# A change to a kernel

A Trainium2 kernel in raw Bass. Each change is traced through the code before it is run; then its result is given, and at the end why.

## The inputs

From the reference program:

~~~python
D_MODEL = 1024
BATCH = 1
SEQ = 1024
DEPTH = 1
DEC_BATCH = 1
DEC_SEQ = 32
PAST_LEN = 128
CHUNK = 64
HEAD_DIM = 64
D_CONV = D_MODEL // 2
CONV_W = 3
SWA_HEADS = 8
SWA_KV = 2
WINDOW = 128
DSA_HEADS = 8
DSA_KV = 2
TOPK_MAX = 256
IDX_HEADS = 4
IDX_DIM = 64
QBLK = 128
D_FF = 2816
FFN_CONV_W = 3
EPS = 1e-6
NEG = -1e30
SCALE = HEAD_DIM ** -0.5
IDX_SCALE = IDX_DIM ** -0.5
SPLIT_SIZES = [D_CONV, D_CONV, D_CONV,
               SWA_HEADS * HEAD_DIM, SWA_KV * HEAD_DIM, SWA_KV * HEAD_DIM,
               DSA_HEADS * HEAD_DIM, DSA_KV * HEAD_DIM, DSA_KV * HEAD_DIM,
               IDX_HEADS * IDX_DIM, IDX_DIM, IDX_HEADS,
               D_MODEL, D_MODEL, D_MODEL]
SPLIT_POINTS = [int(v) for v in np.cumsum(SPLIT_SIZES)[:-1]]
P_IN = int(sum(SPLIT_SIZES))
kernel_name = 'hybrid_streaming_encoder_step'
_drawn_inputs = setup_inputs
def setup_inputs(seed: int = 0) -> dict:
    key = jax.random.key(seed)
    ks = jax.random.split(key, 24)
    def nrm(k, shape, scale):
        return jax.random.normal(k, shape, jnp.float32) * scale
    swa_cache = min(WINDOW, PAST_LEN)
    return {
        'x_prompt': nrm(ks[0], (BATCH, SEQ, D_MODEL), 1.0),
        'x_sample': nrm(ks[1], (DEC_BATCH, DEC_SEQ, D_MODEL), 1.0),
        'state_conv_a': nrm(ks[2], (DEPTH, DEC_BATCH, CONV_W - 1, D_CONV), 0.5),
        'cache_swa_k': nrm(ks[3], (DEPTH, DEC_BATCH, swa_cache, SWA_KV, HEAD_DIM), 1.0),
        'cache_swa_v': nrm(ks[4], (DEPTH, DEC_BATCH, swa_cache, SWA_KV, HEAD_DIM), 1.0),
        'cache_dsa_k': nrm(ks[5], (DEPTH, DEC_BATCH, PAST_LEN, DSA_KV, HEAD_DIM), 1.0),
        'cache_dsa_v': nrm(ks[6], (DEPTH, DEC_BATCH, PAST_LEN, DSA_KV, HEAD_DIM), 1.0),
        'cache_idx_k': nrm(ks[7], (DEPTH, DEC_BATCH, PAST_LEN, IDX_DIM), 1.0),
        'state_ffn_conv': nrm(ks[8], (DEPTH, DEC_BATCH, FFN_CONV_W - 1, D_FF), 1.0),
        'norm_mix': 1.0 + nrm(ks[9], (DEPTH, D_MODEL), 0.1),
        'w_in': nrm(ks[10], (DEPTH, D_MODEL, P_IN), D_MODEL ** -0.5),
        'conv_a': nrm(ks[11], (DEPTH, CONV_W, D_CONV), 0.5),
        'w_a_out': nrm(ks[12], (DEPTH, D_CONV, D_MODEL), D_CONV ** -0.5),
        'attn_sinks': nrm(ks[13], (DEPTH, SWA_HEADS), 0.5),
        'w_swa_o': nrm(ks[14], (DEPTH, SWA_HEADS * HEAD_DIM, D_MODEL), (SWA_HEADS * HEAD_DIM) ** -0.5),
        'w_dsa_o': nrm(ks[15], (DEPTH, DSA_HEADS * HEAD_DIM, D_MODEL), (DSA_HEADS * HEAD_DIM) ** -0.5),
        'w_out': nrm(ks[16], (DEPTH, D_MODEL, D_MODEL), D_MODEL ** -0.5),
        'norm_ffn': 1.0 + nrm(ks[17], (DEPTH, D_MODEL), 0.1),
        'w_gate': nrm(ks[18], (DEPTH, D_MODEL, D_FF), D_MODEL ** -0.5),
        'w_up': nrm(ks[19], (DEPTH, D_MODEL, D_FF), D_MODEL ** -0.5),
        'conv_ffn': nrm(ks[20], (DEPTH, FFN_CONV_W, D_FF), 0.5),
        'w_down': nrm(ks[21], (DEPTH, D_FF, D_MODEL), D_FF ** -0.5),
        'norm_final': 1.0 + nrm(ks[22], (D_MODEL,), 0.1),
    }
def setup_inputs(seed=0):
    import zlib
    import numpy as np
    out = dict(_drawn_inputs(seed))
    spreads = {}
    factors = {'attn_sinks': 45.146}
    for name, (base, spread) in spreads.items():
        noise = np.random.default_rng([zlib.crc32(name.encode()), seed]).standard_normal(out[name].shape)
        drawn = base * np.exp(spread * noise) if base else spread * noise
        out[name] = __import__('jax').numpy.asarray(drawn.astype(out[name].dtype))
    for name, factor in factors.items():
        out[name] = (out[name] * factor).astype(out[name].dtype)
    return out
~~~

## The kernel

This version passes the check below. Parts that the changes do not touch are left out, as marked.

~~~python
from contextlib import ExitStack, contextmanager
import concourse.bass as bass
from concourse import mybir
ALU = mybir.AluOpType
ACT = mybir.ActivationFunctionType
F32 = mybir.dt.float32
F32R = mybir.dt.float32r
BF16 = mybir.dt.bfloat16
P = 128
D = 1024
KT = D // P
SEQ, DEC = 1024, 32
# ... lines 13 to 16 left out
NT = SEQ // P
D_CONV = 512
CT = D_CONV // P
HD = 64
NH, NKV = 8, 2
NJ = NH // NKV
PAST = 128
CHUNK = 64
TOPK, TOPK_S = 256, (PAST + DEC) // 4
# ... lines 26 to 41 left out
J_B = J_GA + KT + 2
J_WG = J_B + NJ + 2
J_GB = J_WG + KT - 2
J_C = J_GB + 2 * KT
# ... lines 46 to 71 left out
SEL = [i for i in range(NT) if (i + 1) * P > TOPK]
# ... lines 73 to 94 left out
    for y, count in enumerate(steps):
# ... lines 96 to 105 left out
        last = place == places[-1]
# ... lines 107 to 124 left out
UNITS = KT // 2
STEPS_W = 1 + NT * NKV * 2
EARLY_UNITS = (UNITS, UNITS - 1)
# ... lines 128 to 147 left out
    def wait(self, mark=None):
# ... lines 149 to 157 left out
def build(nc, ins, outs):
    with ExitStack() as ctx:
# ... lines 160 to 191 left out
        O_SUM = place("attn_sum", [P, NJ, TOK], F32, 30)
# ... lines 193 to 243 left out
        U = place("conv_in", [P, TOK + 4], F32, 42, 2 * 4256)
# ... lines 245 to 262 left out
        QS = place("sample_q", [P, P], F32, 38, 32768 + 640)
        wbase = 42 * UNIT + 4 * 4256
        RAW = place("w_raw", [P, 2, KT, P], F32, 0, wbase)
        WHI = place("w_hi", [P, 2, KT, P], F32R, 0, wbase + 8192)
        WLO = place("w_lo", [P, 2, KT, P], F32R, 0, wbase + 16384)
        WIN = place("w_raw_in_lo", [P, 2, KT, P], F32, 0, wbase + 16384)
# ... lines 269 to 341 left out
        PS = ctx.enter_context(nc.psum_tensor("ps", [P, 8, BANK], F32))
# ... lines 343 to 370 left out
        o_part, o_sum, o_hi, o_lo = sem("o_part"), sem("o_sum"), sem("o_hi"), sem("o_lo")
# ... lines 372 to 409 left out
        def piece_at(buf, j, p):
            return buf[:, j, p * PIECE:(p + 1) * PIECE]
# ... lines 412 to 426 left out
        def halves(ap):
# ... lines 428 to 492 left out
        Y_ORDER = list(Y_BY)
# ... lines 494 to 505 left out
        def tile_at(buf, j):
            return buf[:, bass.ds(j, 1), :].rearrange("p a (b n) -> p (a b) n", b=NB)
        def pairs(kind, first):
            x, q, o = first
            out = []
            window = kind == "window"
            for i in (NT, *range(NT)) if window else (NT, *TILES):
                sample = i == NT
                for g in range(1 if sample else NKV):
                    for half in range(1 if sample else 2):
                        if sample:
                            n, first_block, blocks = PAST + DEC, 0, 2
                            mask = None if window else MASK_S[:, :]
                            sinks, negative = SINK_S[:, :], NEG_SINK[:, NH:NH + NKV]
                        else:
                            first_block = max(i - 1, 0) if window else 0
                            blocks = i + 1 - first_block
                            n = blocks * P
                            if window and i > 0:
                                mask = MASKW[:, :]
                            elif n <= TOPK:
# ... lines 527 to 529 left out
                            head = g * NJ + 2 * half
                            sinks, negative = SINK[:, head:head + 2], NEG_SINK[:, head:head + 2]
                        size = 1 if sample else 2
                        chunks = [list(range(a, min(a + size, blocks))) for a in range(0, blocks, size)]
                        out.append(dict(x=x, i=i, g=g, half=half, sample=sample, window=window, n=n,
                                        first=first_block, chunks=chunks, q=q, mask=mask, sinks=sinks, negative=negative, ub=x % 3,
                                        o=o, last=sample or half == 1))
                        x += 1
                        q += len(chunks)
                        o += sample or half == 1
            return out, (x, q, o)
        WINDOW, _next = pairs("window", (0, 0, 0))
        SPARSE, _next = pairs("sparse", _next)
        for kind in (WINDOW, SPARSE):
            for r, pair in enumerate(kind):
                if pair["window"]:
                    pair["at"], pair["ahead"] = (0, 11904 // 4, 14016 // 4)[r % 3], 2
                elif r < 1 + 2 * NKV * TILES.index(5):
                    pair["at"], pair["ahead"] = (0, 10240 // 4, 5120 // 4)[r % 3], 2
                else:
                    pair["at"], pair["ahead"] = 8192 // 4 * ((r + 1) % 2), 1
                former = kind[max(r - (3 if pair["ahead"] == 2 else 2), 0)]
                pair["free"] = former["q"] + len(former["chunks"]) if r >= 3 else 0
        def front(ps, y):
            found = [p for z, p in enumerate(ps) if z - p["ahead"] == y]
            return found[0] if found else None
        def probs_of(pair, h):
            a = pair["at"] + h * (pair["n"] + (2 if pair["window"] else 0))
# ... lines 558 to 561 left out
        def scores_of(pair, h):
            if pair["window"]:
                return PS[:, 2 * h, 0:pair["n"]]
            return PS[:, 2 * h:2 * h + 2, :].rearrange("p b n -> p (b n)")[:, 0:pair["n"]]
        def sums_bank(pair, g):
            return 6 + g if pair["window"] else 3 if pair["sample"] and g == 1 else 7
        def value_parts(a, b, high):
            parts = V_PARTS[:, a:b, :].rearrange("p t (q d) -> p t q d", d=HD)
            return parts[:, :, 0:4:3, :] if high else parts[:, :, 1:3, :]
        def attn_rows(buf, pair, g):
            n = DEC if pair["sample"] else P
            return buf[HD * g:HD * (g + 1), :, pair["i"] * P:pair["i"] * P + n]
        def attn_bank(pair, g, rows_of_group):
            r, n = HD * rows_of_group, DEC if pair["sample"] else P
            return PS[r:r + HD, sums_bank(pair, g), 0:NJ * n].rearrange("p (j t) -> p j t", j=NJ)
        def parts_before(pair):
            return pair["o"] if pair["window"] else pair["o"] - 1
        def head_bank(k, h):
            return PS[HD * h:HD * (h + 1), NB * k:NB * k + NB, 0:PIECE]
        def groups_of(pair):
            return range(NKV) if pair["sample"] else [pair["g"]]
        X_BATCHES = [(0, 2), (2, 4), (4, 6), (6, NT + 1)]
        R_IDX_C, R_IDX_W, R_IDX_K = 0, 1, 2
        R_B_C, R_B_V = 5, 7
        R_C_C, R_C_V = 10, 14
# ... lines 587 to 596 left out
        def _(sp):
# ... lines 598 to 634 left out
            def gate_loads(n0, gate, split):
                free_slot(n0, 0, 0)
                load(0, plain(0, columns(w_in, C_G + gate * D), to=WIN))
                sp.wait_ge(s_done, 2 * len(WINDOW))
                free(n0, 0, 1)
                load(1, split(0))
                with sp.Fori(1, KT) as j:
# ... lines 642 to 644 left out
                    load(1, split(j))
            def head_rows(w):
                return lambda j: [(RAW[HD * g:HD * (g + 1), 1, 0:NJ, :], w[g, :, :, bass.ds(j * P, P)])
                                  for g in range(NKV)]
            def attention_loads(n0, q, kv):
# ... lines 650 to 652 left out
                with sp.Fori(0, NJ // 2) as i:
                    for k in range(2):
                        free_slot(n0 + 2, i, k)
                        load(k, plain(k, w_in[:, :, bass.ds(i * (2 * P) + (q + k * P), P)], to=WIN))
# ... lines 657 to 666 left out
            with sp.Fori(0, len(LATE_GATES) // 2) as i:
                for k in range(2):
                    free_slot(J_WG, i, k)
                    load(k, plain(k, w_in[:, :, bass.ds(i * (2 * P) + (C_G + (LATE_GATES[0] + k) * P), P)], to=WIN))
# ... lines 671 to 677 left out
            load(0, plain(0, columns(w_in, C_G + 2 * D), to=WIN))
            for r in range(NB):
                with sp.Fori(1 if r == 0 else 0, KT // 2) as i:
                    for k in range(2):
# ... lines 682 to 684 left out
                        sp.dma_start(WIN[:, k, 0:KT // 2, :], w_in[:, 0:KT // 2, at]).then_inc(raw_half[k], 16)
                        free_slot(J_SG + KT * r, i, k)
                        load(k, [(WIN[:, k, a:a + quarter, :], w_in[:, a:a + quarter, at])
                                 for a in (KT // 2, KT // 2 + quarter)])
            sp.wait_ge(s_done, 2 * (len(WINDOW) + len(SPARSE)))
            for m, j in enumerate(SPARSE_ORDER):
                n = J_BC + m
                free(0, n // 2, n % 2)
                load(n % 2, [(RAW[HD * g:HD * (g + 1), n % 2, 0:NJ, :], w_c[g, :, :, j * P:(j + 1) * P])
# ... lines 694 to 735 left out
            def load_halved(g, t):
# ... lines 737 to 739 left out
                elif last > 0:
# ... lines 741 to 815 left out
            for i in Y_ORDER:
                eng, count = y_count(i)
                sp.wait_ge(y_ready[eng], count)
# ... lines 819 to 822 left out
        def _(pool):
# ... lines 824 to 836 left out
            def split(n0, i, k, raw=RAW, tiles=KT):
                pool.wait_ge(hi_ready, n0 + 2 * i + k)
                nc.gpsimd.tensor_tensor(WLO[:, k, 0:tiles, :], raw[:, k, 0:tiles, :], WHI[:, k, 0:tiles, :].bitcast(F32),
                                        ALU.subtract).then_inc(lo_ready, 1)
# ... lines 841 to 1033 left out
            for f in range(1, FT):
# ... lines 1035 to 1043 left out
                gate, sample = U[:, 2 + HALF:2 + SEQ], U[:, SEQ + 4:TOK + 4]
                nc.gpsimd.tensor_tensor(gate, gate, T3[:, HALF:SEQ], ALU.mult)
                nc.gpsimd.tensor_tensor(sample, sample, T3[:, SEQ:TOK], ALU.mult).then_inc(conv_ready, 1)
# ... lines 1047 to 1065 left out
        def _(pe):
# ... lines 1067 to 1083 left out
            def transpose(out, in_, s=None):
# ... lines 1085 to 1087 left out
                if s is not None:
                    last.then_inc(s, 1)
            pe.wait_ge(const_ready, 2)
            def first_unit(b, kind):
# ... lines 1092 to 1097 left out
                elif kind == "lh":
# ... lines 1099 to 1168 left out
            def gates(n0, hi, lo, ready, count):
                with pe.Fori(0, KT) as j:
                    project(n0, j, 0, H_HI, H_LO)
                    pe.wait_ge(ready, count)
# ... lines 1173 to 1178 left out
            def late_gates():
                for q in range(len(LATE_GATES) * NB):
                    w, p = q // NB, q % NB
                    if p == 0:
                        pe.wait_ge(lo_ready, J_WG + w)
                    if q >= 2:
                        pe.wait_ge(gate_out, 1 + q - 1)
                    for t in range(KT):
                        for wt, x in ((WHI, H_HI), (WHI, H_LO), (WLO, H_HI)):
                            last = nc.tensor.matmul(piece_bank(q), wt[:, w % 2, t, :], piece_at(x, t, p),
                                                    start=t == 0 and wt is WHI and x is H_HI,
                                                    stop=t == KT - 1 and wt is WLO)
# ... lines 1191 to 1194 left out
            def sparse_gates():
                for n in range(J_SG, J_BC):
                    a, b = ROUNDS[(n - J_SG) // KT]
                    q = n - J_SG
                    if q < 1:
                        pe.wait_ge(lo_ready, n)
                    else:
                        pe.wait_ge(lo_half, q)
                    if n > J_SG:
                        pe.wait_ge(taken[(n - 1) % 2], evicted(n - 1))
                    for t in range(KT):
                        if t == KT // 2 and q >= 1:
                            pe.wait_ge(lo_ready, n)
                        for wt, x in ((WHI, H_HI), (WHI, H_LO), (WLO, H_HI)):
                            last = nc.tensor.matmul(PS[:, 6, 0:b - a], wt[:, n % 2, t, :], x[:, t, a:b],
                                                    start=t == 0 and wt is WHI and x is H_HI,
                                                    stop=t == KT - 1 and wt is WLO)
                        if t == KT // 2 - 1:
                            last.then_inc(half_done, 1)
                        if t == KT - 1:
                            last.then_inc(job_done, 1)
                        yield
            late, sparse = late_gates(), sparse_gates()
            def fill(units):
                for _ in range(units):
                    next(late)
# ... lines 1221 to 1229 left out
            def attention_jobs(n0, side, r_c, k_tiles):
# ... lines 1231 to 1248 left out
                if side == 1:
                    fill(EARLY_UNITS[0])
# ... lines 1251 to 1253 left out
            def qk(pair):
                x, n = pair["x"], pair["n"]
                if x >= 1:
                    pe.wait_ge(masked, 2 * x)
                if pair["sample"]:
                    pe.wait_ge(staged, 5 if pair["window"] else 7)
                    for h in range(2):
                        rows = slice(HD * h, HD * (h + 1))
                        nc.tensor.matmul(scores_of(pair, h), QS[rows, :], KS[rows, :],
                                         start=True, stop=True).then_inc(s_done, 1)
                    return
                m, at, k0 = 2 * pair["g"] + pair["half"], pair["i"] * P, pair["first"] * P
                k_hi, k_lo = K_HI[pair["g"]], K_LO[pair["g"]]
                if pair["i"] == 0:
                    pe.wait_ge(taken[m % 2], evicted((J_B if pair["window"] else J_C) + 2 + m))
                if n <= BANK:
                    for h in range(2):
                        for k in (k_hi, k_lo):
                            last = nc.tensor.matmul(scores_of(pair, h), Q_PARTS[h][:, m, at:at + P], k[:, k0:k0 + n],
                                                    start=k is k_hi, stop=k is k_lo)
                        last.then_inc(s_done, 1)
                    return
                blocks = [(a, min(a + BANK, n)) for a in range(0, n, BANK)]
                for a, b in blocks:
                    for h in range(2):
                        nc.tensor.matmul(scores_of(pair, h)[:, a:b], Q_PARTS[h][:, m, at:at + P],
                                         k_hi[:, k0 + a:k0 + b], start=True, stop=False)
                for a, b in blocks:
                    for h in range(2):
                        rows = slice(HD * h, HD * (h + 1))
                        last = nc.tensor.matmul(scores_of(pair, h)[:, a:b], Q_PARTS[h][rows, m, at:at + P],
                                                k_lo[rows, k0 + a:k0 + b], start=False, stop=True)
                        if b == n:
                            last.then_inc(s_done, 1)
            def pt(pair, c):
# ... lines 1289 to 1294 left out
                for at, b in enumerate(pair["chunks"][c]):
                    rows = DEC if pair["sample"] and b == 1 else P
                    for h in range(2):
                        last = h == 1 and b == pair["chunks"][c][-1]
                        transpose(PS[0:rows, 4 + q % 2, (2 * at + h) * P:(2 * at + h + 1) * P],
                                  probs_of(pair, h)[:, b * P:b * P + rows], pt_done if last else None)
            def pv(pair, c):
                q, g = pair["q"] + c, pair["g"]
                pe.wait_ge(pt_hi, q + 1)
                pe.wait_ge(pt_lo, q + 1)
                if c == 0 and pair["half"] == 0:
                    before = pair["o"] - (1 if pair["sample"] or (pair["i"], g) == (0, 0) or not pair["window"] else 2)
                    if before >= 0:
                        pe.wait_ge(o_sum, before + 1)
                blocks = len(pair["chunks"]) * (1 if pair["sample"] else 2)
                for at, b in enumerate(pair["chunks"][c]):
                    if pair["sample"]:
                        v, rows = (VC[:, :], P) if b == 0 else (VS[0:DEC, :], DEC)
                        for h in range(NKV):
                            last = nc.tensor.matmul(PS[:, sums_bank(pair, h), 0:P], v, PT_S[0:rows, q % 2, h * P:(h + 1) * P],
# ... lines 1315 to 1318 left out
                    for p in (PT_HI, PT_LO):
                        last = nc.tensor.matmul(PS[:, sums_bank(pair, g),
                                                   2 * P * pair["half"]:2 * P * (pair["half"] + 1)],
                                                V_PARTS[:, key, g * P:(g + 1) * P],
                                                p[:, q % 2, 2 * P * at:2 * P * (at + 1)],
                                                start=b == 0 and p is PT_HI, stop=end and p is PT_LO)
                last.then_inc(pv_done, 1)
            def attend_window(ps):
                for pair in ps[0:2]:
                    qk(pair)
                pe.wait_ge(taken[1], evicted(J_B + NJ + 1))
                fill(EARLY_UNITS[1])
                for y, pair in enumerate(ps):
                    units = units_before(y + 1) - units_before(y)
                    if y + 2 < len(ps):
                        qk(ps[y + 2])
                    pt(pair, 0)
                    fill(units)
                    if y > 0:
# ... lines 1338 to 1344 left out
            def attend_sparse(ps):
                for pair in ps[0:2]:
                    qk(pair)
                fill_sparse(-1, 1)
                pe.wait_ge(taken[1], evicted(J_C + NJ + 1))
                for y, pair in enumerate(ps):
                    late = y + 2 < len(ps) and ps[y + 2]["ahead"] == 1
                    if y + 2 < len(ps) and not late:
                        qk(ps[y + 2])
                    for c in range(len(pair["chunks"])):
# ... lines 1355 to 1358 left out
                        elif y > 0:
                            pv(ps[y - 1], len(ps[y - 1]["chunks"]) - 1)
                    if late:
                        qk(ps[y + 2])
# ... lines 1363 to 1371 left out
            attend_sparse(SPARSE)
# ... lines 1373 to 1387 left out
            def out_product(m, q, hi, lo, first=False, mix=None):
# ... lines 1389 to 1392 left out
                for t in range(KH):
                    for w, x in ((WO_HI[q], hi), (WO_HI[q], lo), (WO_LO[q], hi)):
                        for b in range(2):
                            last = nc.tensor.matmul(
                                PS[:, 2 * pair + b, 0:QP], w[:, t * P:(t + 1) * P], x(t, b * QP, (b + 1) * QP),
                                start=first and t == 0 and w is WO_HI[q] and x is hi,
                                stop=t == KH - 1 and w is WO_LO[q], skip_group_check=not first)
# ... lines 1400 to 1405 left out
            for m in OUT_PAIRS:
                if m == 1:
                    pe.wait_ge(taken[0], evicted(J_WO))
                elif m == 3:
# ... lines 1410 to 1448 left out
            def product(f, q, pair, first, hi, lo, columns=slice(0, HALF), tile=0, ready=None):
                pe.wait_ge(q_lo_ready, products_before(f) + q + 1)
                for t in range(KH):
                    if f == 1 and ready is not None:
                        pe.wait_ge(ready, KH + t + 1)
                    for w, x in ((WQ_HI[q], hi), (WQ_HI[q], lo), (WQ_LO[q], hi)):
                        for b in range(2):
                            a = columns.start + b * QP
                            last = nc.tensor.matmul(
                                PS[:, 2 * pair + b, 0:QP], w[:, t * P:(t + 1) * P], x[:, tile + t, a:a + QP],
                                start=first and t == 0 and w is WQ_HI[q] and x is hi,
                                stop=t == KH - 1 and w is WQ_LO[q], skip_group_check=not first)
                last.then_inc(product_done, 1)
            pe.wait_ge(rb_ready, 3)
            later = slice(HALF, TOK)
            for f in range(1, FT):
# ... lines 1465 to 1467 left out
                elif f == 2:
# ... lines 1469 to 1491 left out
            def down_jobs(g):
                nf = DOWN_GROUPS[g]
                for j in range(KT):
# ... lines 1495 to 1505 left out
                    for t in range(nf):
                        if j == 0:
                            pe.wait_ge(f_lo, jobs_before(g) + t + 1)
                        for w, x in ((WHI, F_HI[t]), (WHI, F_LO[t]), (WLO, F_HI[t])):
                            for b in range(NB):
                                last = nc.tensor.matmul(
                                    PS[:, NB * k + b, 0:PIECE], w[:, k, t, :], x[:, b * PIECE:(b + 1) * PIECE],
                                    start=t == 0 and w is WHI and x is F_HI[t], stop=t == nf - 1 and w is WLO)
                    last.then_inc(job_done, 1)
            def pair_product(m, q, hi, lo, first=False, ready=None, between=None):
                s, p, pair = m // PAIRS, m % PAIRS, pair_banks(m, q)
                pe.wait_ge(pair_lo, pair_count(m, q))
                for t in range(KD):
                    if p == 0 and ready is not None:
                        pe.wait_ge(*ready(s, t))
                    for w, x in ((DQ_HI[q], hi), (DQ_HI[q], lo), (DQ_LO[q], hi)):
                        for b in range(2):
                            last = nc.tensor.matmul(
                                PS[:, 2 * pair + b, 0:QP], w[:, t * P:(t + 1) * P], x(t, b * QP, (b + 1) * QP),
                                start=first and t == 0 and w is DQ_HI[q] and x is hi,
                                stop=t == KD - 1 and w is DQ_LO[q], skip_group_check=not first)
# ... lines 1527 to 1533 left out
            def down_pairs(s):
                for m in range(PAIRS * s, PAIRS * (s + 1)):
# ... lines 1536 to 1554 left out
                    elif p == 0:
# ... lines 1556 to 1570 left out
            def y_rows(i):
                n, r = Y_ORDER.index(i), rows_of(i)
                first = (0, 2, 6)[n % 3]
                if n >= 3:
                    eng, count = y_count(Y_ORDER[n - 3])
                    pe.wait_ge(y_ready[eng], count)
# ... lines 1577 to 1595 left out
        def _(act):
            def copy(out, in_):
                return nc.scalar.activation(out, in_, ACT.Copy)
            def split(n0, i, k, raw=RAW, tiles=KT):
                act.wait_ge(raw_full[k], 32 * (n0 // 2 + i + k))
                if n0 == J_FFN:
                    act.wait_ge(pair_done, out_count(OUT_PAIRS[-1], Q_S4 if k else Q_S1))
                elif not (isinstance(i, int) and n0 + 2 * i + k <= 2):
                    act.wait_ge(job_done, n0 + 2 * i + k - 2)
                copy(WHI[:, k, 0:tiles, :], raw[:, k, 0:tiles, :]).then_inc(hi_ready, 1)
            def split_half(q, part):
                k, n, tiles = q % 2, J_SG + q, slice(KT // 2 * part, KT // 2 * (part + 1))
# ... lines 1608 to 1613 left out
                copy(WHI[:, k, tiles, :], WIN[:, k, tiles, :]).then_inc(hi_half if part == 0 else hi_ready, 1)
            def following(n0, i, k, raw=RAW, tiles=KT):
                split(n0, i, 1, raw, tiles) if k == 0 else split(n0, i + 1, 0, raw, tiles)
# ... lines 1617 to 1623 left out
            for i in range(NT + 1):
                r = rows_of(i)
                if i == 3:
                    split(0, 0, 1)
# ... lines 1628 to 1636 left out
                elif i >= 5:
# ... lines 1638 to 1643 left out
            for n in range(1, J_A):
# ... lines 1645 to 1647 left out
                if n < 3:
                    for p0 in (0, HD):
                        rows = slice(p0, p0 + HD)
# ... lines 1651 to 1687 left out
            for m in range(3 * CT):
# ... lines 1689 to 1697 left out
                elif m % 3 == 1:
# ... lines 1699 to 1711 left out
            def late_gate(q):
# ... lines 1713 to 1715 left out
                else:
                    done(J_WG, 0, w)
                if q == 0:
                    act.wait_ge(stored[1], 16 * 6)
                if p == 0 and w >= 2:
                    act.wait_ge(taken[w % 2], evicted(J_WG + w - 2))
                nc.scalar.activation(LATE[:, w % 2, p, :], piece_bank(q), ACT.Tanh, scale=0.5).then_inc(gate_out, 1)
                if p == 0 and w > 0:
                    split(0, (J_WG + w + 1) // 2, (J_WG + w + 1) % 2, WIN)
            def sparse_gates(y, c):
                _, splits, ended = SPARSE_SLOTS[y, c]
                for q, part in splits:
                    split_half(q, part)
                if ended is None:
                    return
                n, j = J_SG + ended, ended % KT
                out, fit = sparse_gate(ended // KT, j)
                a, b = ROUNDS[ended // KT]
                done(0, n // 2, n % 2)
                if ended == 0:
                    act.wait_ge(masks_out, len(SEL) - 1)
                nc.scalar.activation(out, fit(PS[:, 6, 0:b - a]), ACT.Tanh, scale=0.5).then_inc(taken[n % 2], 1)
                if ended + 2 >= J_BC - J_SG:
                    split(0, n // 2 + 1, n % 2, tiles=CT)
# ... lines 1740 to 1746 left out
            def attention_jobs(n0, side, r_c, k_tiles):
# ... lines 1748 to 1752 left out
                own = [slice(HD * g, HD * (g + 1)) for g in range(NKV)]
# ... lines 1754 to 1758 left out
                act.wait_ge(q_hi, (2 * NJ + 1) * (side - 1) + 1)
                for g in range(NKV):
                    copy(K_HI[g][own[1 - g], :], K_HI[g][own[g], :].bitcast(F32))
                following(n0, 0, 1, WIN)
                done(n0, 0, 1)
                copy(tokens(V_T[:, :]), group(1)).then_inc(taken[1], 1)
                for m in range(NJ):
                    i, k = 1 + m // 2, m % 2
                    following(n0, i, k, WIN)
# ... lines 1768 to 1776 left out
                    for h in range(2):
                        j = NJ // 2 * (m % 2) + h
                        sample = copy(QS[HD * (m // 2):HD * (m // 2 + 1), j * DEC:(j + 1) * DEC],
                                      PS[HD * h:HD * (h + 1), NB * k + 2, at:at + DEC])
                    if m == NJ - 1:
                        sample.then_inc(staged, 1)
                    for h in range(2):
                        copy(tokens(Q_PARTS[h][HD * h:HD * (h + 1), m, :]), head_bank(k, h)).then_inc(q_hi, 1)
            def rows_from(dst, tiles, r, side):
                for m, (a, b) in enumerate(tiles):
# ... lines 1787 to 1794 left out
                    if dst is V_ROWS and n == P:
                        copy(value_parts(a, b, True), src.rearrange("p t (g d) -> p t g d", g=NKV)).then_inc(v_hi, 1)
                        act.wait_ge(v_lo, 2 * (side - 1) + m + 1)
                    elif dst is V_ROWS:
                        copy(VS[0:n, :], src[:, 0, :])
                    copy(dst[0:n, a:b, :], src).then_inc(rows_out, 1)
            def exp(pair, h):
                x, ub = pair["x"], pair["ub"]
                act.wait_ge(masked, 2 * x + h + 1)
                if h == 0 and pair["window"]:
                    act.wait_ge(sink_in, x + 1)
                p = with_sink(pair, h) if pair["window"] else probs_of(pair, h)
                nc.scalar.activation(p, p, ACT.Exp, bias=stat[:, ub, 1, h:h + 1], scale=-1.0,
                                     accum_out=stat[:, ub, 2, h:h + 1]).then_inc(exp_done, 1)
# ... lines 1809 to 1812 left out
            def pt_high(pair, c):
# ... lines 1814 to 1817 left out
                if pair["sample"]:
                    rows = DEC if c == 1 else P
                    copy(PT_S[0:rows, q % 2, 0:P], PS[0:rows, 4 + q % 2, 0:P]).then_inc(pt_hi, 1)
                else:
                    n = 2 * P * len(pair["chunks"][c])
                    copy(PT_HI[:, q % 2, 0:n], PS[:, 4 + q % 2, 0:n]).then_inc(pt_hi, 1)
            def low_share(pair):
                if not pair["sample"]:
                    g = pair["g"]
                    act.wait_ge(pv_done, pair["q"] + len(pair["chunks"]))
                    copy(attn_rows(O_SUM, pair, g), attn_bank(pair, g, 1 - g)).then_inc(o_part, 1)
            def output(pair):
                act.wait_ge(o_sum, pair["o"] + 1)
                for g in groups_of(pair):
                    last = copy(attn_rows(O_HI, pair, g), attn_rows(O_SUM, pair, g))
                last.then_inc(o_hi, 1)
            def attend_window(ps):
                for pair in ps[0:2]:
                    exp(pair, 0)
                    exp(pair, 1)
                normalise(ps[0], 1)
                for y, pair in enumerate(ps):
                    ahead = front(ps, y)
                    after = ps[y + 1] if y + 1 < len(ps) else None
                    if y > 1 and ps[y - 2]["last"]:
                        low_share(ps[y - 2])
                    pt_high(pair, 0)
                    if after:
                        normalise(after, 1)
                    if ahead:
                        exp(ahead, 0)
                    for c in range(1, len(pair["chunks"])):
                        pt_high(pair, c)
                    if ahead:
                        exp(ahead, 1)
                    if y > 2 and ps[y - 3]["last"]:
                        output(ps[y - 3])
                    if y == 0:
                        split(J_WG, 0, 1, WIN)
                    for q in pieces_of(y):
                        late_gate(q)
                output(ps[-3])
                low_share(ps[-1])
                output(ps[-1])
            def attend_sparse(ps):
                act.wait_ge(raw_full[1], 32 * evicted(J_SG + 1))
                act.wait_ge(job_done, J_SG - 1)
                for part in range(2):
                    tiles = slice(KT // 2 * part, KT // 2 * (part + 1))
                    copy(WHI[:, 1, tiles, :], AHEAD[:, tiles, :]).then_inc(hi_half if part == 0 else hi_ready, 1)
                sparse_gates(-1, 0)
                for pair in ps[0:2]:
                    exp(pair, 0)
                    exp(pair, 1)
                normalise(ps[0], 1)
                sparse_gates(-1, 1)
                for y, pair in enumerate(ps):
                    ahead, count = front(ps, y), len(pair["chunks"])
                    after = ps[y + 1] if y + 1 < len(ps) else None
                    for c in range(max(count, 4)):
                        if c < count:
                            pt_high(pair, c)
                            sparse_gates(y, c)
                        if c == 0 and after and after["ahead"] == 2:
                            normalise(after, 1)
                        if c == 0 and y > 0 and ps[y - 1]["last"]:
                            low_share(ps[y - 1])
                        if c < 2 and ahead:
                            exp(ahead, c)
                        if c == 2 and after and after["ahead"] == 1:
                            normalise(after, 1)
                    if y > 0 and ps[y - 1]["last"]:
                        output(ps[y - 1])
                low_share(ps[-1])
                output(ps[-1])
                sparse_gates(len(ps), 0)
# ... lines 1894 to 1897 left out
            attend_sparse(SPARSE)
# ... lines 1899 to 1905 left out
            for m in range(KT):
# ... lines 1907 to 1911 left out
                if n + 2 <= J_WO:
                    done(0, n // 2, n % 2)
                    split(0, n // 2 + 1, n % 2, tiles=tiles_of(n + 2))
# ... lines 1915 to 1987 left out
            split(J_FFN, 0, 0)
            split(J_FFN, 0, 1)
# ... lines 1990 to 2010 left out
            def snap(f, m):
# ... lines 2012 to 2015 left out
                copy(halves(to[:, :]), bank_pair(pair)).then_inc(snapped, 1)
# ... lines 2017 to 2025 left out
            def down_high(n, tiles):
                split(0, n // 2, n % 2, tiles=tiles)
# ... lines 2028 to 2036 left out
            def pair_high(m, *which):
                jobs = J_DOWN[HALVED[m // PAIRS] - 1]
                for q in which:
# ... lines 2040 to 2045 left out
                    elif m % PAIRS == 0 and q in (Q_S3, Q_A22):
                        act.wait_ge(job_done, jobs + KT - 1)
                    elif m > 0:
# ... lines 2049 to 2167 left out
        def _(dve):
            step = Steps(dve, vector_step)
            V_ = nc.vector
            def split(n0, i, k):
                dve.wait_ge(hi_ready, n0 + 2 * i + k)
                V_.tensor_tensor(WLO[:, k, :, :], RAW[:, k, :, :], WHI[:, k, :, :].bitcast(F32),
                                 ALU.subtract).then_inc(lo_ready, 1)
# ... lines 2175 to 2417 left out
            def attention_jobs(n0, side, r_v, *work):
                heads = (2 * NJ + 1) * (side - 1)
                def low(m, k, which=(0, 1)):
                    for h in which:
                        own, other = slice(HD * h, HD * (h + 1)), slice(HD * (1 - h), HD * (2 - h))
                        dve.wait_ge(q_hi, heads + 1 + 2 * m + h + 1)
# ... lines 2424 to 2427 left out
                for m in range(NJ + 2):
# ... lines 2429 to 2440 left out
                    if m == NJ + 1 and side == 2:
                        to_mask(SEL[1])
                        to_mask(SEL[2])
                    if m == 0:
                        dve.wait_ge(q_hi, heads + 1)
                        dve.wait_ge(lo_ready, n0 + 1)
                        own = [slice(HD * g, HD * (g + 1)) for g in range(NKV)]
# ... lines 2448 to 2453 left out
                    elif m > 1:
                        low(m - 2, k, (0,) if m == NJ + 1 else (0, 1))
                return lambda: low(NJ - 1, (NJ + 1) % 2, (1,))
            def mask_min(pair, h):
                x, ub, n, window = pair["x"], pair["ub"], pair["n"], pair["window"]
# ... lines 2459 to 2461 left out
                if h == 0 and not window and not pair["sample"] and pair["x"] == SPARSE[1]["x"]:
# ... lines 2463 to 2465 left out
                if pair["mask"] is None:
# ... lines 2467 to 2471 left out
                else:
                    first = pair["negative"][:, h:h + 1] if window else 3.4e38
# ... lines 2474 to 2484 left out
            def window_step(ahead, after, pair):
# ... lines 2486 to 2489 left out
                if ahead:
                    mask_min(ahead, 0)
                    mask_min(ahead, 1)
                if pair:
                    pt_low(pair, 0)
                    if pair["sample"]:
                        pt_low(pair, 1)
            def pt_low(pair, c):
                q = pair["q"] + c
                if pair["sample"]:
# ... lines 2500 to 2506 left out
                                     PT_HI[:, q % 2, 0:n].bitcast(F32), ALU.subtract).then_inc(pt_lo, 1)
            def output(pair):
                if pair["sample"]:
                    dve.wait_ge(pv_done, pair["q"] + len(pair["chunks"]))
                    for g in range(NKV):
                        last = V_.tensor_copy(attn_rows(O_SUM, pair, g), attn_bank(pair, g, g))
                else:
                    g, out = pair["g"], attn_rows(O_SUM, pair, pair["g"])
                    dve.wait_ge(o_part, parts_before(pair))
                    last = V_.tensor_tensor(out, attn_bank(pair, g, g), out, ALU.add)
                last.then_inc(o_sum, 1)
            def attend(ps, last_low):
                window = ps[0]["window"]
                for pair in ps[0:2]:
                    mask_min(pair, 0)
                    mask_min(pair, 1)
                    if pair is ps[0]:
                        last_low()
                if window:
                    window_step(None, ps[0], None)
                else:
                    invert(ps[0], 0)
                    invert(ps[0], 1)
                for y, pair in enumerate(ps):
                    ahead, count = front(ps, y), len(pair["chunks"])
                    after = ps[y + 1] if y + 1 < len(ps) else None
                    if window:
                        window_step(ahead, after, pair)
                    else:
                        early = after and after["ahead"] == 2
                        if early:
                            invert(after, 0)
                            invert(after, 1)
                        if ahead:
                            mask_min(ahead, 0)
                            mask_min(ahead, 1)
                        for c in range(max(count, 4)):
                            if c < count:
                                pt_low(pair, c)
                            if c == 0 and y > 0 and ps[y - 1]["last"]:
                                output(ps[y - 1])
                            if c <= 1 and after and not early:
                                invert(after, c)
                            at = 2 * pair["g"] + pair["half"]
                            if c >= 4 - LAST_ROUNDS.get(pair["i"], (0,) * 4)[at]:
                                select((TILES[-1], 1))
                        if pair["i"] == TILES[-2] and at == 2:
                            to_mask(TILES[-1])
                    if window and y > 1 and ps[y - 2]["last"]:
                        output(ps[y - 2])
                    if window and y % 2 == 1 and y < 28:
# ... lines 2558 to 2572 left out
            last_low = attention_jobs(J_B, 1, R_B_V, ((NT, TOPK_S // 8), (SEL[3], 2)), ((SEL[5], 3),),
                                      ((SEL[5], 2), (SEL[3], 1)), ((SEL[5], 3),), ((SEL[5], 2),))
            attend(WINDOW, last_low)
# ... lines 2576 to 2580 left out
            last_low = attention_jobs(J_C, 2, R_C_V, ((SEL[2], 4), (SEL[1], 2)), *[((SEL[2], 3), (SEL[1], 2))] * 3,
                                      ((SEL[2], 2), (SEL[1], 1)), ((SEL[2], 1), (SEL[1], 1)))
            attend(SPARSE, last_low)
# ... lines 2584 to 2611 left out
            def out_weights(m, *which):
                for q in which:
# ... lines 2614 to 2616 left out
                    elif q == Q_S2:
                        dve.wait_ge(pair_sum, out_sums(m, Q_S1))
                    elif q == Q_S4:
                        dve.wait_ge(pair_sum, out_sums(m, Q_S2))
                    elif m > 1:
# ... lines 2622 to 2630 left out
            def out_add(m, q):
# ... lines 2632 to 2634 left out
                to = halves(out_to(m, q))
# ... lines 2636 to 2655 left out
            def mix_raw(j, d):
# ... lines 2657 to 2660 left out
                elif d == 4:
# ... lines 2662 to 2721 left out
            split(J_FFN, 0, 0)
            out_add(3, Q_S3)
            split(J_FFN, 0, 1)
# ... lines 2725 to 2757 left out
            def gate_first(f):
# ... lines 2759 to 2761 left out
                V_.tensor_tensor(halves(U[:, 2:2 + HALF]), bank_pair(Y_PAIR), halves(X1[:, :]),
                                 ALU.add).then_inc(first_gate, 1)
            def up_last(f):
                dve.wait_ge(product_done, products_before(f) + Q_S3 + 1)
                dve.wait_ge(snapped, 3 * (f - 1) + 3)
                V_.tensor_tensor(halves(Z1[:, :]), bank_pair(x_pair(f)), halves(Z1[:, :]), ALU.add).then_inc(last_up, 1)
# ... lines 2768 to 3052 left out
~~~

## The check

Each version is built for the chip and then run in the instruction-level simulator with its race detector on. The run must end, and the outputs must be finite and agree with the reference within bounds. A version can fail by a data race, a semaphore race, a deadlock, NaN or inf, wrong values, a read of memory that it has not written, or a refusal by the build. The simulator fills memory that was never written with NaN and refuses most reads of bytes that still belong to an earlier tile. The race detector takes semaphore waits and drains, with what follows from them, as order. Queue order serves between TensorE's matmuls and transposes, except in the row-tile case below; on another engine it does not order a compute instruction's write after an earlier compute instruction's read, whatever the distance. It also counts as data races, when nothing orders them, two engines on one PSUM bank and 32-partition quadrant, reads included; two matmuls from different row tiles of one tiling mode into one bank and quadrant; and two Pool instructions in which different Q7 cores both read or both write the same 16 partitions, the cores being counted from each operand's start partition. A wait on an engine's compute instruction covers its earlier compute instructions. Most reads of SBUF or PSUM bytes last written under another tensor's name are refused, padding included.

## Change 1, to the kernel above

~~~diff
--- before.py
+++ after.py
@@ -548,6 +548,8 @@
                     pair["at"], pair["ahead"] = (0, 10240 // 4, 5120 // 4)[r % 3], 2
                 else:
                     pair["at"], pair["ahead"] = 8192 // 4 * ((r + 1) % 2), 1
+                pair["halves"] = not (pair["window"] or pair["sample"])
+                pair["summed"] = SPARSE[0]["o"] + r if pair["halves"] else pair["o"]
                 former = kind[max(r - (3 if pair["ahead"] == 2 else 2), 0)]
                 pair["free"] = former["q"] + len(former["chunks"]) if r >= 3 else 0
         def front(ps, y):
@@ -571,11 +573,15 @@
         def attn_rows(buf, pair, g):
             n = DEC if pair["sample"] else P
             return buf[HD * g:HD * (g + 1), :, pair["i"] * P:pair["i"] * P + n]
+        def heads(pair):
+            return slice(2 * pair["half"], 2 * pair["half"] + 2) if pair["halves"] else slice(0, NJ)
+        def summed_rows(buf, pair, g):
+            return attn_rows(buf, pair, g)[:, heads(pair), :]
         def attn_bank(pair, g, rows_of_group):
             r, n = HD * rows_of_group, DEC if pair["sample"] else P
-            return PS[r:r + HD, sums_bank(pair, g), 0:NJ * n].rearrange("p (j t) -> p j t", j=NJ)
+            return PS[r:r + HD, sums_bank(pair, g), 0:NJ * n].rearrange("p (j t) -> p j t", j=NJ)[:, heads(pair), :]
         def parts_before(pair):
-            return pair["o"] if pair["window"] else pair["o"] - 1
+            return pair["summed"] if pair["window"] else pair["summed"] - 1
         def head_bank(k, h):
             return PS[HD * h:HD * (h + 1), NB * k:NB * k + NB, 0:PIECE]
         def groups_of(pair):
@@ -1302,7 +1308,9 @@
                 q, g = pair["q"] + c, pair["g"]
                 pe.wait_ge(pt_hi, q + 1)
                 pe.wait_ge(pt_lo, q + 1)
-                if c == 0 and pair["half"] == 0:
+                if c == 0 and pair["halves"]:
+                    pe.wait_ge(o_sum, max(SPARSE[0]["summed"], pair["summed"] - 2) + 1)
+                elif c == 0 and pair["half"] == 0:
                     before = pair["o"] - (1 if pair["sample"] or (pair["i"], g) == (0, 0) or not pair["window"] else 2)
                     if before >= 0:
                         pe.wait_ge(o_sum, before + 1)
@@ -1825,9 +1833,9 @@
                 if not pair["sample"]:
                     g = pair["g"]
                     act.wait_ge(pv_done, pair["q"] + len(pair["chunks"]))
-                    copy(attn_rows(O_SUM, pair, g), attn_bank(pair, g, 1 - g)).then_inc(o_part, 1)
+                    copy(summed_rows(O_SUM, pair, g), attn_bank(pair, g, 1 - g)).then_inc(o_part, 1)
             def output(pair):
-                act.wait_ge(o_sum, pair["o"] + 1)
+                act.wait_ge(o_sum, pair["summed"] + 1)
                 for g in groups_of(pair):
                     last = copy(attn_rows(O_HI, pair, g), attn_rows(O_SUM, pair, g))
                 last.then_inc(o_hi, 1)
@@ -1877,12 +1885,16 @@
                     for c in range(max(count, 4)):
                         if c < count:
                             pt_high(pair, c)
-                            sparse_gates(y, c)
                         if c == 0 and after and after["ahead"] == 2:
                             normalise(after, 1)
-                        if c == 0 and y > 0 and ps[y - 1]["last"]:
+                        if c == 0 and count == 1 and ahead:
+                            exp(ahead, 0)
+                            exp(ahead, 1)
+                        if c < count:
+                            sparse_gates(y, c)
+                        if c == 0 and y > 0:
                             low_share(ps[y - 1])
-                        if c < 2 and ahead:
+                        if c < 2 and count > 1 and ahead:
                             exp(ahead, c)
                         if c == 2 and after and after["ahead"] == 1:
                             normalise(after, 1)
@@ -2511,7 +2523,7 @@
                     for g in range(NKV):
                         last = V_.tensor_copy(attn_rows(O_SUM, pair, g), attn_bank(pair, g, g))
                 else:
-                    g, out = pair["g"], attn_rows(O_SUM, pair, pair["g"])
+                    g, out = pair["g"], summed_rows(O_SUM, pair, pair["g"])
                     dve.wait_ge(o_part, parts_before(pair))
                     last = V_.tensor_tensor(out, attn_bank(pair, g, g), out, ALU.add)
                 last.then_inc(o_sum, 1)
@@ -2543,7 +2555,7 @@
                         for c in range(max(count, 4)):
                             if c < count:
                                 pt_low(pair, c)
-                            if c == 0 and y > 0 and ps[y - 1]["last"]:
+                            if c == 0 and y > 0:
                                 output(ps[y - 1])
                             if c <= 1 and after and not early:
                                 invert(after, c)
~~~

### Trace

1. The diff, hunk by hunk.
 - Pair tables: new `pair["halves"]` (true for sparse non-sample pairs) and `pair["summed"]` (`SPARSE[0]["o"] + r` for those, else `o`).
 - Helpers: new `heads` and `summed_rows`. `attn_bank` is sliced to two heads for such pairs, and `parts_before` uses `summed`.
 - PE `pv`: with `halves`, both halves wait on `o_sum` at `max(SPARSE[0]["summed"], pair["summed"] - 2) + 1`.
 - ACT `low_share` and `output`: `O_SUM` rows by half, `o_part`, and the wait on `o_sum` by `summed`.
 - ACT `attend_sparse`: `low_share` for every pair. `exp(ahead, ...)` moves before `sparse_gates` where `count == 1`.
 - DVE `output`: adds two heads, touching `O_SUM`, bank 7 and `o_sum`.
 - DVE `attend`: `output(ps[y - 1])` after every sparse pair.

2. Numbering. `WINDOW` holds one sample plus 8·2·2 = 32 pairs, giving 1 + 16 = 17 values of `o`. The sparse sample therefore has `o` = 17 and `summed` = 17. Sparse pair r = 1 has `summed` 18, r = 2 has 19, r = 3 has 20. Each non-last half now makes an `output` too, so `o_sum` rises by one per sparse pair: 18 after the sample, 19 after r = 1, 20 after r = 2. This agrees with `act.wait_ge(o_sum, pair["summed"] + 1)`.

3. Does `o_part` keep pace? The window phase gives 16 increments and the samples give none. Pair r = 1 makes the 17th, and `parts_before` returns 18 - 1 = 17. Pair r = 2 makes the 18th and asks for 18. The last pair keeps the same offset. Waits and increments match, so the DVE never adds before its own half's low share.

4. Shapes. `attn_rows` gives [64, 4, 128], and `[:, heads(pair), :]` gives [64, 2, 128]. `attn_bank` gives the same, at columns 0:256 for half 0 and 256:512 for half 1. `pv` writes `2 * P * pair["half"]` onward, the same columns. Sample and window pairs keep `slice(0, NJ)`. ACT and DVE may both read PSUM in fp32, and the outputs are in SBUF. The two low shares of one tile and group write disjoint heads of `O_SUM`, so the sums come from the right data if ordered.

5. Final rounding to `O_HI`. It still runs only at `last`, and waits for `summed + 1` of the second half. DVE increments follow its outputs in order, so the first half's add is covered as well. For half 1 of r = 2 the wait is 20, which needs both 19 and 20. This closes.

6. The moved `exp`. With one chunk, ACT runs `exp(ahead, 0)` and `exp(ahead, 1)` before `sparse_gates(y, 0)`. They need `masked`, which the DVE raises in `mask_min(ahead, ...)` before `pt_low` of the same step. For `ahead` = 2 that needs `qk(ps[y + 2])`, which PE issues at the top of step y, before any gate fill. Half 1 was formerly issued at c = 1, which runs because of `max(count, 4)`, so no exp is lost or doubled: `count > 1` guards the old place. No cycle appears in the printed lines.

7. The new wait in `pv`, by hand.
 - r = 1: max(17, 16) + 1 = 18, so the sample's output is finished.
 - r = 2: max(17, 17) + 1 = 18, again only the sample.
 - r = 3: max(17, 18) + 1 = 19, the output of r = 1.
 - A middle pair r = 12: `summed` 29, wait 28, the output of r = 10.
 - The last pair waits for the output two places before it, in the same way.
 So the wait always leaves the immediately preceding pair's output open.

8. Is a distance of two enough for the banks? `sums_bank` is unchanged: `6 + g if pair["window"] else 3 if pair["sample"] and g == 1 else 7`. Every sparse non-sample pair accumulates in bank 7. The window phase alternates banks 6 and 7, whereas the sparse phase does not. Halves use other columns, but the matmul's output is `PS[:, 7, ...]`, all 128 partitions and so all four quadrants. The readers are `attn_bank(pair, g, 1 - g)` on ACT and `attn_bank(pair, g, g)` on DVE, each in 64 of those partitions. The Trainium skill's PSUM page says that accesses by two engines to one bank and quadrant collide even at disjoint columns.

9. Could another semaphore order `pv(y, 0)` after the reads of pair y-1? For a pair y with several chunks, PE runs `pt(y, 0)`, then `pv(ps[y - 1], last)`, then `pt(y, 1)`, then `pv(y, 0)`. That last call waits `pt_hi` and `pt_lo` at q + 1. ACT raises `pt_hi` in `pt_high(pair, 0)` and issues `low_share(ps[y - 1])` afterwards. DVE raises `pt_lo` in `pt_low(pair, 0)` and issues `output(ps[y - 1])` afterwards. Both waits are met before the readers have been issued. ACT's reader waits on `pv_done` of pair y-1, which PE raised just before, and DVE's waits on `o_part`, which ACT's read raises. Nothing there holds the next `pv` back.

10. Before the edit, half 1 needed no such wait, since nobody read bank 7 between halves, and half 0 waited for `o - 1 + 1`, the preceding output. Both protections are gone: half 1 now follows an in-between read, and half 0 waits one output too few. Take r = 2 against r = 1: PE needs only 18 while the DVE's read of bank 7 ends by raising 19.

11. Could the left-out lines in `pt` or the gate fill close it? `pt(y, 1)` reads probabilities finished earlier and writes bank 4 or 5, whose previous user is the chunk before. A fill waits on `taken`, and ACT's increment in `sparse_gates(y, 0)` precedes `low_share`. An ACT gate also says nothing of the DVE's add, which follows `o_part`. Those lines are hidden, but no data need there reaches `o_sum` of pair y-1, and the edit does not touch them.

12. Weighing. Counts, head slices and the moved `exp` hold, with no cycle found. The fault met first is PE writing bank 7 for pair r while ACT and DVE still read pair r-1 there, from the first sparse tile onward. The detector looks for ordering, so lucky timing would not hide it. The forecast is a data race of the PSUM-bank kind.

Verdict before the run: it fails with a data race (chance of passing: 6 in 100).

### Result

The version failed with a data race.

~~~text
PsumBankConflict: PSUM bank conflict (core 0): PE WRITE(ps) and the earlier DVE READ(ps) both use PSUM bank 7, partitions 0-31, and nothing orders them: the earlier instruction is DVE instruction #781 and engine PE is only synchronized with DVE instructions through #780.
Prior Instruction I-19985 : DVE TensorTensor wait:S[o_part]>=17 out=[dt.float32@attn_sum_74_set:[[4224, 64], [1056, 2], [1, 128]]] in=[dt.float32@ps_set+3584:[[4096, 64], [1, 256]], dt.float32@attn_sum_74_set:[[4224, 64], [1056, 2], [1, 128]]] op=AluOpType.add  update:S[o_sum]++1
Current Instruction I-6469 :  PE Matmult wait:S[o_sum]>=18 out=[dt.float32@ps_set+3840:[[4096, 128], [1, 256]]] in=[dt.float32r@probs_t_hi_225_set+512:[[1024, 128], [1, 256]], dt.float32r@v_parts_224_set:[[2048, 128], [1, 128]]] start_tensor_calc=True stop_tensor_calc=False tile_size=(128, 128) tile_position=(0, 0) 
~~~

## Trying a fix

Steps 7 to 10 found it: the message's PE write at `ps_set+3840` is r = 2, half 1, waiting 18, while DVE #781 reads r = 1 at `ps_set+3584` and raises 19. Each half needs its predecessor's output, hence `summed`; the wait in `pv` covers both halves.

~~~diff
--- before.py
+++ after.py
@@ -1310,5 +1310,5 @@
                 pe.wait_ge(pt_lo, q + 1)
                 if c == 0 and pair["halves"]:
-                    pe.wait_ge(o_sum, max(SPARSE[0]["summed"], pair["summed"] - 2) + 1)
+                    pe.wait_ge(o_sum, pair["summed"])
                 elif c == 0 and pair["half"] == 0:
                     before = pair["o"] - (1 if pair["sample"] or (pair["i"], g) == (0, 0) or not pair["window"] else 2)
~~~

For r = 1, 2 and 3 the wait is now 18, 19 and 20, the immediately preceding output. That output follows `o_part`, so ACT's read is covered too. The new risk is a cycle for half 1 through `sparse_gates(y, 0)`, yet half 0 already waited this way before the change. A left-out later count on `o_sum` by `o` is the other risk. Both look smaller than the likelihood of passing. Chance of passing: 84 in 100.

The patched version passed the check.

The run confirms the wait of `summed` in `pv`; the patched version was not run on a chip. The patch cures the fault, since one output wait puts both readers before the next matmul. It gives up only the change's distance of two outputs; the half-wise sums and the moved `exp` stay. The forecast's risks, a cycle through `sparse_gates(y, 0)` and a later count by `o` in left-out lines, did not show. No run tested the moved `exp` alone.

## Why change 1 failed

The rule is in the check's text and on the Trainium skill's PSUM page: two engines may not use one PSUM bank and 32-partition quadrant unordered. Before the change, `low_share` and `output` ran only after `last`, so nothing read the bank between halves, and half 0 waited for the preceding output.

A chip would be harmed when the two overlap: the skill reports `PSUM_COLLISION`, status 1004, and mostly wrong data for the reader. Not run on a chip.

The trace in hindsight. The forecast was right, and steps 7, 8 and 10 carry it. Two side statements are false. Step 7's closing "always" fails at r = 1, whose wait of 18 covers the output of the pair just before it, the sample; it holds from r = 2 on. Step 11 says that the previous user of bank 4 or 5 is the chunk before, but `4 + q % 2` alternates, so it is the chunk two before. Neither changes the forecast. Step 1 leaves out that `normalise(after, 1)` now also comes before `sparse_gates(y, 0)`. Step 9 argues only for pairs with several chunks, while r = 2, the pair in the message, likely has one; the order of `TILES` is left out. Step 9's PE order and step 11's claim that no hidden need reaches `o_sum` also rested on left-out lines. The message settles step 11 for this pair, since it finds nothing that orders the two accesses. The ACT read named in step 12 is likely unordered too, but the message names only DVE. The patched version's one wait covers both, because DVE adds only after `o_part`.

To carry over. When a PSUM result is drained in smaller parts, and a matmul's wait is loosened to two outputs back, check that successive matmuls use different banks or different 32-partition quadrants, or that another wait orders them after the reads. Disjoint columns of one bank do not separate two engines.
